# A change to a kernel

A Trainium2 kernel in Tile. Each change is traced through the code before it is run; then its result is given, and at the end why.

## The inputs

From the reference program:

~~~python
D_MODEL = 1024
BATCH = 1
SEQ = 4096
DEPTH = 1
N_MIXERS = 4
EPS = 1e-6
NEG = -1e30
BIG = 1e30
T5_BUCKETS = 32
T5_MAX_DIST = 128
ATTN_HEADS = 16
HEAD_DIM = D_MODEL // ATTN_HEADS
KV_HEADS = 4
GQA = ATTN_HEADS // KV_HEADS
Q_BLOCK = 128
SWA_WINDOW = 128
RWKV_HEAD = 64
RWKV_HEADS = D_MODEL // RWKV_HEAD
RWKV_LORA_W = 64
RWKV_LORA_A = 64
RWKV_GN_EPS = 64e-5
NSA_CMP_LEN = 32
NSA_CMP_STRIDE = 16
NSA_CMP_HIDDEN = 128
NSA_SEL_LEN = 64
NSA_TOPK = 16
NSA_WINDOW = 512
NSA_SEL_QCHUNK = 64
LRU_WIDTH = 1280
LRU_BLOCKS = 16
LRU_BLOCK = LRU_WIDTH // LRU_BLOCKS
LRU_C = 8.0
CONV_WIDTH = 4
kernel_name = "hybrid_swa_rwkv7_nsa_rglru_trunk"
~~~

The reference program's inputs, by name, type and shape:

~~~text
x: float32 [1, 4096, 1024]
t5_table: float32 [32, 16]
norm_g: float32 [1, 1024]
final_g: float32 [1024]
a_w_in: float32 [1, 1024, 2560]
a_sinks: float32 [1, 16]
a_w_out: float32 [1, 1024, 1024]
b_mu: float32 [0, 6, 1024]
b_w_in: float32 [0, 1024, 4096]
b_w0: float32 [0, 1024]
b_w1: float32 [0, 1024, 64]
b_w2: float32 [0, 64, 1024]
b_a0: float32 [0, 1024]
b_a1: float32 [0, 1024, 64]
b_a2: float32 [0, 64, 1024]
b_k_k: float32 [0, 1024]
b_k_a: float32 [0, 1024]
b_r_k: float32 [0, 16, 64]
b_lnx_w: float32 [0, 1024]
b_lnx_b: float32 [0, 1024]
b_w_out: float32 [0, 1024, 1024]
c_w_in: float32 [0, 1024, 3632]
c_cmp_pos_k: float32 [0, 32, 64]
c_cmp_k_w1: float32 [0, 2048, 128]
c_cmp_k_w2: float32 [0, 128, 64]
c_cmp_pos_v: float32 [0, 32, 64]
c_cmp_v_w1: float32 [0, 2048, 128]
c_cmp_v_w2: float32 [0, 128, 64]
c_w_out: float32 [0, 1024, 1024]
d_w_in: float32 [0, 1024, 2560]
d_conv_w: float32 [0, 4, 1280]
d_conv_b: float32 [0, 1280]
d_gate_a_w: float32 [0, 16, 80, 80]
d_gate_a_b: float32 [0, 1280]
d_gate_x_w: float32 [0, 16, 80, 80]
d_gate_x_b: float32 [0, 1280]
d_lambda: float32 [0, 1280]
d_w_out: float32 [0, 1280, 1024]
~~~

## The kernel

This version passes the check below. Parts that the changes do not touch are left out, as marked.

~~~python
import math
from contextlib import ExitStack
import numpy as np
import concourse.bass as bass
import concourse.tile as tile
from concourse import mybir
from concourse._compat import with_exitstack
F32 = mybir.dt.float32
F16 = mybir.dt.float16
I32 = mybir.dt.int32
AF = mybir.ActivationFunctionType
OP = mybir.AluOpType
AX = mybir.AxisListType
T = 4096
D = 1024
H = 16
G = 4
HD = 64
P = 128
KC = D // P
TB = 256
NTB = T // TB
WIN = 128
BUCKETS = 32
MAX_DIST = 128
EPS = 1e-6
BIG = 1e34
SX = 2.0 ** 6
SW = 2.0 ** 6
SQ = 2.0 ** 4
SP = 2.0 ** 10
SY = 2.0 ** 2
SO = 2.0 ** 8
PROJ = SX * SW
SCORE = SQ * SQ * math.sqrt(HD)
YS = SY / (SQ * SP * 2.0 * PROJ)
# ... lines 37 to 48 left out
def tile_swa_block(ctx, tc, x, xt, t5, norm_g, final_g, w_q, w_kv, w_z, sinks, w_out, hot, out):
    nc = tc.nc
    NQ, NKV = H * HD, G * HD
    const = ctx.enter_context(tc.tile_pool(name="const", bufs=1))
    work = ctx.enter_context(tc.tile_pool(name="work", bufs=1))
    start = ExitStack()
    ramp = start.enter_context(tc.tile_pool(name="ramp", bufs=1))
    pools = {}
    def open_attn():
        start.close()
        pools["attn"] = ctx.enter_context(tc.tile_pool(name="attn", bufs=1, reuse_waits="tile"))
    def atile(shape, dt, tag, bufs):
# ... lines 61 to 67 stand in the diff
    nc.vector.memset(mhalf, -0.5)
# ... lines 69 to 84 stand in the diff
    RIGHT = ("11", "t1", "t2", "21", "t3", "22", "t4")
# ... lines 86 to 91 stand in the diff
    wqs = {n: dram.tile([P, 4, 2, 512], F16, name=f"wqs{n}") for n in range(NRES, 7)}
    wzs = {n: dram.tile([P, 4, 2, 512], F16, name=f"wzs{n}") for n in set(LEFT) | set(BLOCKS)}
    wos = {n: dram.tile([P, 4, 2, 512], F16, name=f"wos{n}") for n in set(RIGHT) | set(BLOCKS)}
    def split(hi, lo, f, scale):
        nc.scalar.activation(hi, f, AF.Copy, scale=scale)
        nc.vector.scalar_tensor_tensor(lo, f, scale, hi, op0=OP.mult, op1=OP.subtract)
    def load_kv(kc):
        st = work.tile([P, 512], F32, tag=("q00", "q01", "q10", "q11", "z00", "z01", "z10", "z11")[kc], name="wst",
                       bufs=1)
        nc.sync.dma_start(st, w_kv[kc * P:(kc + 1) * P, :])
        return st
    def load_pair(w, c, st):
# ... lines 104 to 106 left out
    def factor(name, left, st):
        def blk(i, j):
            return st[:, j - 1, (i - 1) * 512:i * 512] if left else st[:, i - 1, (j - 1) * 512:j * 512]
        if name[0] not in "st":
            return blk(int(name[0]), int(name[1]))
        dst, l, r, op = {"s1": ((2, 1), (2, 1), (2, 2), OP.add), "s2": ((2, 1), (2, 1), (1, 1), OP.subtract),
                         "s3": ((1, 1), (2, 2), (2, 1), OP.subtract), "s4": ((1, 2), (1, 2), (2, 1), OP.subtract),
                         "t1": ((1, 2), (1, 2), (1, 1), OP.subtract), "t2": ((1, 2), (2, 2), (1, 2), OP.subtract),
                         "t3": ((1, 1), (1, 2), (1, 1), OP.subtract), "t4": ((2, 1), (2, 1), (1, 2), OP.subtract)}[name]
        nc.gpsimd.tensor_tensor(blk(*dst), blk(*l), blk(*r), op=op)
        return blk(*dst)
    def g_of(name, left, c):
        return gs[:, 4 * int(name[1]) - 4 + c:4 * int(name[1]) - 3 + c] if left else SO
# ... lines 120 to 126 left out
    def plain_z(name, raw):
        w = work.tile([P, 4, 2, 512], F16, tag="ws", name="ws", bufs=3)
        for c in range(4):
            split(w[:, c, 0], w[:, c, 1], factor(name, True, raw[c]), g_of(name, True, c))
        WS["z", name] = w
        nc.scalar.dma_start(wzs[name], w)
    def plain_o(c):
# ... lines 134 to 136 left out
    def sums(w, c, left, to):
        st = work.tile([P, 2, D], F32, tag="xin", name="wst", bufs=1)
        load_pair(w, c, st)
        if left:
            for j in range(2):
                nc.scalar.activation(st[:, j, :], st[:, j, :], AF.Copy, scale=gs[:, 4 * j + c:4 * j + c + 1])
        for n, name in enumerate(LEFT if left else RIGHT):
            if name[0] in "st":
                to(n, name, c, factor(name, left, st))
    def sum_q(n, name, c, f):
        split(wq[n][:, c, 0], wq[n][:, c, 1], f, 1.0)
    def sum_z(n, name, c, f):
        to_dram(wzs[name], c, f, 1.0)
    def sum_o(n, name, c, f):
        to_dram(wos[name], c, f, SO)
    ji = const.tile([P, P], I32, name="ji")
    nc.gpsimd.iota(ji, pattern=[[1, P]], base=0, channel_multiplier=-1)
    ident = const.tile([P, P], F32, name="ident")
    nc.vector.tensor_scalar(ident, ji, 0.0, None, op0=OP.is_equal)
    own_m = const.tile([P, P], F16, name="own_m")
    nc.vector.tensor_scalar(own_m, ji, 0.0, None, op0=OP.is_ge)
    ij = const.tile([P, HD], I32, name="ij")
    for a in range(2):
        nc.gpsimd.iota(ij[a * HD:(a + 1) * HD], pattern=[[-1, HD]], base=0, channel_multiplier=1)
    sel = const.tile([P, HD], I32, name="sel")
    nc.vector.tensor_scalar(sel, ij, 0.0, None, op0=OP.is_ge)
    pre = const.tile([P, 2, P], F32, name="pre")
    nc.vector.memset(pre[:, 0, HD:], -BIG)
    nc.vector.memset(pre[:, 1, :HD], 0.0)
    for r in range(2):
# ... lines 167 to 182 stand in the diff
        for t in range(2):
            nc.tensor.transpose(p[:, t * P:(t + 1) * P], xs[tb, t].to_broadcast([P, P]), ident)
        rows[tb] = p
    def x_scale(tb, i):
        f = xf[tb, i]
        nc.vector.tensor_tensor(f, f, rows[tb][:, None, :].to_broadcast([P, 4, TB]), op=OP.mult)
    XB, XS = {}, {}
    def x_split(tb, i):
        d = work.tile([P, 4, 2, TB], F16, tag=f"xb{i}", name="xb", bufs=1)
# ... lines 192 to 203 stand in the diff
        XS[tb, n] = d
    PASSES = ((0, 0), (0, 1), (1, 0))
    def right_x(tb, name, kc, xi):
        if name[0] == "t":
            return XS[tb, name][:, kc, xi, :]
        i, t = int(name[0]) - 1, int(name[1]) - 1
        return XB[tb, i][:, kc, xi, t * P:(t + 1) * P]
    WS = {}
    def load_s(key, name, src):
        WS[key, name] = work.tile([P, 4, 2, 512], F16, tag="ws", name="ws", bufs=3)
        nc.sync.dma_start(WS[key, name], src)
    def stream(key, name):
        return lambda kc, wi: WS[key, name][:, kc, wi, :]
    def left_q(name):
        n = LEFT.index(name)
        return (lambda kc, wi: wq[n][:, kc, wi, :]) if n < NRES else stream("q", name)
    def left_q_plain(name):
        return lambda kc, wi: wq[HOME[name]][:, kc, wi, :]
    def left_z(name):
        return stream("z", name)
    def product_t(tb, left, right, p, place, fresh):
        for c in range(4):
            k = 0
            for kc in range(4):
                for wi, xi in PASSES:
                    nc.tensor.matmul(place(p, c), left(kc, wi)[:, c * P:(c + 1) * P], right_x(tb, right, kc, xi),
# ... lines 230 to 232 left out
    def place_q(p, c):
        return p.rearrange("p (b s c i) -> p b c s i", b=2, s=2, c=2)[:, c // 2, c % 2]
    def place_z(p, c):
# ... lines 236 to 238 left out
    def proj_k(tb, gp, p):
        k = 0
        for kc in range(KC):
            for wi, xi in PASSES:
                nc.tensor.matmul(p[:, gp * TB:(gp + 1) * TB], wkv[:, kc, wi, gp * P:(gp + 1) * P], xx(tb, xi, kc),
                                 start=k == 0, stop=k == 23)
                k += 1
    Q, V, Z = {}, {}, {}
    K = const.tile([P, 2, 2, 2, P + TB], F16, name="K")
    nc.vector.memset(K[:, :, :, :, TB:], 0.0)
    def copy_m(p, scale):
        m = work.tile([P, 512], F32, tag="mc", name="mc", bufs=4)
        nc.scalar.activation(m, p, AF.Copy, scale=scale)
        return m
    def add_m(p, m):
        c = work.tile([P, 512], F32, tag="cc", name="cc", bufs=2)
        nc.vector.tensor_tensor(c, p, m, op=OP.add)
        return c
    def add_mm(a, b):
        c = work.tile([P, 512], F32, tag="cc", name="cc", bufs=2)
        nc.gpsimd.tensor_tensor(c, a, b, op=OP.add)
        return c
    def done_q(tb, gp, t, f):
        q = work.tile([P, 2, 512], F16, tag=f"q{gp}{t}", name="q", bufs=1)
        for e in range(2):
            own, other = slice(e * HD, (e + 1) * HD), slice((1 - e) * HD, (2 - e) * HD)
# ... lines 265 to 280 stand in the diff
            for wi, xi in PASSES:
                nc.tensor.matmul(p[:, t * TB:(t + 1) * TB], xx(tb, xi, kc)[:, t * P:(t + 1) * P],
# ... lines 283 to 288 stand in the diff
        pv = p.rearrange("p (t f) -> p t f", t=2)
        f = work.tile([P, 2, NKV], F32, tag="vf", name="vf", bufs=2)
        VF[tb] = f
# ... lines 292 to 303 stand in the diff
        nc.vector.tensor_tensor(dv[:, :, 1, :], d, dv[:, :, 0, :], op=OP.subtract)
    def done_z(tb, gp, t, f):
        z = work.tile([P, 512], F32, tag=f"z{gp}{t}", name="z", bufs=1)
        nc.scalar.activation(z, f, AF.Tanh, scale=0.5 / PROJ)
        nc.vector.scalar_tensor_tensor(z, z, 1.0, f, op0=OP.add, op1=OP.mult)
        Z[tb, gp, t] = z
    bias = const.tile([P, H // 2, HD + P], F32, name="bias")
    sink = const.tile([P, G, 2, 2], F32, name="sink")
    gf = const.tile([P, D], F32, name="gf")
    def make_bias():
        th = const.tile([BUCKETS, H], F32, name="th")
        nc.sync.dma_start(th, t5)
        hb = work.tile([BUCKETS, 2 * WIN], F32, tag="mc", name="hb", bufs=4)
        nc.sync.dma_start(hb, hot)
        s1 = const.tile([P, H], F32, name="s1")
        nc.sync.dma_start(s1, bass.AP(tensor=sinks.tensor, offset=sinks.offset, ap=[[0, P], [1, H]]))
        pe = ps("tp", 2)
        nc.tensor.matmul(pe[:H, :2 * WIN], th, hb, start=True, stop=True)
        row = work.tile([H, 2 * WIN], F32, tag="cc", name="row", bufs=2)
        nc.vector.tensor_scalar(row, pe[:H, :2 * WIN], SCORE, None, op0=OP.mult)
        scr = dram.tile([H, HD, 2 * WIN], F32, name="scr")
        nc.sync.dma_start(scr, row[:, None, :].to_broadcast([H, HD, 2 * WIN]))
        for e in range(2):
            src = bass.AP(tensor=scr.tensor, offset=scr.offset + e * HD * 2 * WIN + HD - 1,
                          ap=[[2 * WIN - 1, HD], [2 * HD * 2 * WIN, H // 2], [1, HD + P]])
            nc.sync.dma_start(bias[e * HD:(e + 1) * HD], src)
        nc.sync.dma_start(gf, bass.AP(tensor=final_g.tensor, offset=final_g.offset, ap=[[0, P], [1, D]]))
# ... lines 331 to 344 stand in the diff
                lhs = q[:, e, (2 * hp + r) * P:(2 * hp + r + 1) * P]
                for hl in range(2):
                    k = K[:, e, hl, self.gp]
                    if r == 0:
                        rhs = k[:, self.t * P:self.t * P + 3 * HD]
                    else:
                        a = k[:, self.t * P + 3 * HD:self.t * P + 4 * HD]
# ... lines 352 to 403 stand in the diff
            self.pt[e] = w
            self.pm[e] = atile([P, 2, 512], F16, f"pm{e}", 1)
            nc.vector.tensor_tensor(self.pm[e].rearrange("p l (h q) -> p (l h) q", h=4),
# ... lines 407 to 413 stand in the diff
            else:
                todo = [(self.pt, V[tb] if t else V[tb - 1], 1 - t), (self.pm, DV[tb], t)]
            n = 3 * len(todo)
            k = 0
            for w, v, vt in todo:
                for vi, pi in PASSES:
                    for e in range(2):
                        g = 2 * self.gp + e
                        nc.tensor.matmul(o[e * HD:(e + 1) * HD, :], v[:, vt, vi, g * HD:(g + 1) * HD], w[e][:, pi],
                                         start=k == 0, stop=k == n - 1)
                    k += 1
            self.o = o
        def gate(self):
            y = atile([P, 512], F32, f"y{self.gp}{self.t}", 1)
            nc.vector.scalar_tensor_tensor(y, self.o, YS, Z[self.tb, self.gp, self.t], op0=OP.mult, op1=OP.mult)
            Y[self.tb, self.t, self.gp] = y
    Y = {}
    R = {}
    def load_r(tb):
        r = atile([P, 2, D], F32, "r", 1)
        for t in range(2):
            R[tb, t] = r[:, t, :]
# ... lines 436 to 450 stand in the diff
    def product_o(left, right, p, fresh):
        k = 0
        for c in range(4):
            for wi, yi in PASSES:
                nc.tensor.matmul(p, YO[left][:, yi, c * P:(c + 1) * P], right(c, wi), start=fresh and k == 0,
                                 stop=k == 11, skip_group_check=not fresh)
                k += 1
    def res(tb, t, eh):
        return R[tb, t][:, eh * 512:(eh + 1) * 512]
    CS = 1.0 / (SY * SO)
# ... lines 461 to 478 stand in the diff
        r0 = tb * TB + t * P
# ... lines 480 to 608 stand in the diff
    kv = [load_kv(kc) for kc in range(KC)]
    raw = {}
    for c in range(4):
        st = (work.tile([P, 2, D], F32, tag="ws", name="wst", bufs=3) if c < 3 else
              ramp.tile([P, 2, D], F32, tag="raw3", name="wst", bufs=1))
        raw["q", c] = load_pair(w_q, c, st)
    for c in range(3):
        raw["z", c] = load_pair(w_z, c, ramp.tile([P, 2, D], F32, tag=f"raw{c}", name="wst", bufs=1))
    for i in range(2):
        x_split(0, i)
        for kc in range(4 * i, 4 * i + 4):
            split(wkv[:, kc, 0], wkv[:, kc, 1], kv[kc], gs[:, kc:kc + 1])
    for name in BLOCKS:
        for c in range(4):
# ... lines 623 to 641 stand in the diff
    nc = bacc.Bacc("TRN2", target_bir_lowering=False, num_devices=1, dynamic_dma_scratch_size=1024)
    arrays, args = {}, []
    def give(name, a):
        a = np.ascontiguousarray(a)
        arrays[name] = a
        args.append(nc.dram_tensor(name, a.shape, mybir.dt.from_np(a.dtype), kind="ExternalInput").ap())
    def rows(a):
        return np.asarray(a, np.float32)
    x = rows(inputs["x"]).reshape(T, D)
    w = rows(inputs["a_w_in"]).reshape(D, -1)
    nq, nkv = H * HD, G * HD
    def heads(a):
        return a.reshape(D, 2, 2, H // G, HD).transpose(0, 1, 3, 2, 4).reshape(D, nq)
    give("in_x", x)
    give("in_xt", x.reshape(NTB, TB, KC, P).transpose(0, 3, 2, 1))
# ... lines 657 to 662 left out
    give("in_wo", rows(inputs["a_w_out"]).reshape(2, 2, H // G, HD, D).transpose(0, 2, 1, 3, 4).reshape(nq, D))
    give("in_hot", one_hot_buckets())
    args.append(nc.dram_tensor("out_0", (T, D), F32, kind="ExternalOutput").ap())
# ... lines 666 to 668 left out
    return np.asarray(r.results[0]["out_0"]).reshape(1, T, D)
~~~

## The check

Each version is built for the chip and then run in the instruction-level simulator with its race detector on. The run must end, and the outputs must be finite and agree with the reference within bounds. A version can fail by a data race, a semaphore race, a deadlock, NaN or inf, wrong values, a read of memory that it has not written, or a refusal by the build. The simulator fills memory that was never written with NaN and refuses most reads of bytes that still belong to an earlier tile. Tile gives a tile its slot at its first write; tiles of one tag take their slots in the order in which the code first writes them, while other ready work may be reordered; a deadlock over slots is found when the kernel is built. The race detector takes semaphore waits and drains, with what follows from them, as order. Queue order serves between TensorE's matmuls and transposes, except in the row-tile case below; on another engine it does not order a compute instruction's write after an earlier compute instruction's read, whatever the distance. It also counts as data races, when nothing orders them, two engines on one PSUM bank and 32-partition quadrant, reads included; two matmuls from different row tiles of one tiling mode into one bank and quadrant; and two Pool instructions in which different Q7 cores both read or both write the same 16 partitions, the cores being counted from each operand's start partition. A wait on an engine's compute instruction covers its earlier compute instructions. Most reads of SBUF or PSUM bytes last written under another tensor's name are refused, padding included.

## Change 1, to the kernel above

~~~diff
--- before.py
+++ after.py
@@ -61,7 +61,7 @@
         return pools["attn"].tile(shape, dt, tag=tag, name=tag, bufs=bufs)
     psum = ctx.enter_context(tc.tile_pool(name="psum", bufs=1, space=bass.MemoryType.PSUM))
     dram = ctx.enter_context(tc.tile_pool(name="dram", bufs=1, space=bass.MemoryType.DRAM))
-    def ps(tag, bufs, shape=(P, 512), dt=F32):
+    def ps(tag, bufs=1, shape=(P, 512), dt=F32):
         return psum.tile(list(shape), dt, tag=tag, name=tag, bufs=bufs)
     gs = const.tile([P, KC], F32, name="gs")
     mhalf = const.tile([P, 1], F32, name="mhalf")
@@ -69,16 +69,18 @@
     warm = const.tile([P, 1], F32, name="warm")
     nc.scalar.activation(warm, mhalf, AF.Square)
     xin, xf = {}, {}
-    def load_x(tb):
+    def load_xin(tb):
         xi = work.tile([P, 2, D], F32, tag="xin", name="xin", bufs=1)
         for t in range(2):
             xin[tb, t] = xi[:, t, :]
             r0 = tb * TB + t * P
             nc.sync.dma_start(xin[tb, t], x[r0:r0 + P, :])
+    def load_xf(tb):
         for i in range(2):
             xf[tb, i] = work.tile([P, 4, TB], F32, tag="xf", name="xf", bufs=2)
             nc.sync.dma_start(xf[tb, i], xt[tb, :, 4 * i:4 * i + 4, :])
-    load_x(0)
+    load_xin(0)
+    load_xf(0)
     nc.scalar.dma_start(gs, norm_g.rearrange("(c p) -> p c", p=P))
     ORDER = (("11", "X"), ("s1", "Z"), ("s2", "X"), ("12", "W"), ("s3", "X"), ("s4", "Z"), ("22", "X"))
     LEFT = ("11", "s1", "s2", "12", "s3", "s4", "22")
@@ -86,6 +88,7 @@
     PLAIN = {"q": 2, "z": 3, "o": 3}
     BLOCKS = ("11", "12", "21", "22")
     NRES = 6
+    STATIC = 75
     HOME = {"11": 0, "21": 1, "22": 2, "12": 3}
     wq = [const.tile([P, 4, 2, 512], F16, name=f"wq{n}") for n in range(NRES)]
     wkv = const.tile([P, KC, 2, 512], F16, name="wkv")
@@ -167,16 +170,19 @@
         nc.vector.tensor_scalar(pre[:, r, r * HD:(r + 1) * HD], ij, 0.0, -BIG, op0=OP.is_lt, op1=OP.mult)
     nc.vector.tensor_scalar(gs, gs, SW, None, op0=OP.mult)
     xs = {}
-    def junk():
-        return work.tile([P, D], F16, tag="op", name="junk", bufs=4)
-    def x_norm(tb, t):
-        rs = work.tile([P, 1], F32, tag="rs", name="rs", bufs=2)
-        nc.scalar.activation(junk(), xin[tb, t], AF.Square, accum_out=rs)
-        ms = work.tile([P, 1], F32, tag="ms", name="ms", bufs=2)
-        nc.vector.tensor_scalar(ms, rs, 1.0 / (D * SX * SX), EPS / (SX * SX), op0=OP.mult, op1=OP.add)
-        rr = work.tile([P, 1], F32, tag="rr", name="rr", bufs=2)
+    sq = {}
+    def x_square(tb, t):
+        sq[tb, t] = work.tile([P, 1], F32, tag="rs", name="rs", bufs=2)
+        nc.scalar.activation(xin[tb, t], xin[tb, t], AF.Square, accum_out=sq[tb, t])
+    def power(s, scale, eps, tag):
+        ms = work.tile([P, 1], F32, tag=tag + "ms", name="ms", bufs=2)
+        nc.vector.tensor_scalar(ms, s, scale, eps, op0=OP.mult, op1=OP.add)
+        rr = work.tile([P, 1], F32, tag=tag + "rr", name="rr", bufs=2)
         nc.gpsimd.tensor_tensor(rr, ms, mhalf, op=OP.pow)
-        xs[tb, t] = rr
+        return rr
+    def x_factor(tb):
+        for t in range(2):
+            xs[tb, t] = power(sq.pop((tb, t)), 1.0 / (D * SX * SX), EPS / (SX * SX), "x")
     rows = {}
     def x_row(tb):
         p = ps("tp", 2)[:, 0:TB]
@@ -192,12 +198,15 @@
         nc.scalar.activation(d[:, :, 0, :], xf[tb, i], AF.Copy)
         nc.vector.tensor_tensor(d[:, :, 1, :], xf[tb, i], d[:, :, 0, :], op=OP.subtract)
         XB[tb, i] = d
+    def x_blk(tb, i, j):
+        return xf[tb, i - 1][:, :, (j - 1) * P:j * P]
+    SUM = {"t1": ((1, 2), (1, 2), (1, 1)), "t2": ((1, 2), (2, 2), (1, 2)),
+           "t3": ((1, 1), (1, 2), (1, 1)), "t4": ((2, 1), (2, 1), (1, 2))}
     def x_sum(tb, n):
-        b = {(i, j): xf[tb, i - 1][:, :, (j - 1) * P:j * P] for i in (1, 2) for j in (1, 2)}
-        dst, l, r = {"t1": ((1, 2), (1, 2), (1, 1)), "t2": ((1, 2), (2, 2), (1, 2)),
-                     "t3": ((1, 1), (1, 2), (1, 1)), "t4": ((2, 1), (2, 1), (1, 2))}[n]
-        s = b[dst]
-        nc.gpsimd.tensor_tensor(s, b[l], b[r], op=OP.subtract)
+        dst, l, r = (x_blk(tb, *b) for b in SUM[n])
+        nc.gpsimd.tensor_tensor(dst, l, r, op=OP.subtract)
+    def x_sum_split(tb, n):
+        s = x_blk(tb, *SUM[n][0])
         d = work.tile([P, 4, 2, P], F16, tag=f"x{n}", name="xs", bufs=1)
         nc.scalar.activation(d[:, :, 0, :], s, AF.Copy)
         nc.vector.tensor_tensor(d[:, :, 1, :], s, d[:, :, 0, :], op=OP.subtract)
@@ -265,16 +274,16 @@
             nc.scalar.activation(q[own, e], f[own], AF.Copy, scale=SQ / PROJ)
             nc.vector.scalar_tensor_tensor(q[other, e], f[own], SQ / PROJ, q[own, e], op0=OP.mult, op1=OP.subtract)
         Q[tb, gp, t] = q
-    def evac_k(tb, p):
-        nc.vector.tensor_copy(K[:, :, :, :, 0:P], K[:, :, :, :, TB:])
+    def evac_k(tb, p, e):
+        if e == 0:
+            nc.vector.tensor_copy(K[:, :, :, :, 0:P], K[:, :, :, :, TB:])
         pv = p.rearrange("p (g t) -> p g t", g=2)
-        for e in range(2):
-            own, other = slice(e * HD, (e + 1) * HD), slice((1 - e) * HD, (2 - e) * HD)
-            hi, lo = (K[own, e, hl, :, P:] for hl in range(2))
-            nc.scalar.activation(hi, pv[own], AF.Copy, scale=SQ / PROJ)
-            nc.vector.scalar_tensor_tensor(lo, pv[own], SQ / PROJ, hi, op0=OP.mult, op1=OP.subtract)
-            nc.scalar.activation(K[other, e, 0, :, P:], pv[own], AF.Copy, scale=SQ / PROJ)
-            nc.vector.tensor_copy(K[other, e, 1, :, P:], lo)
+        own, other = slice(e * HD, (e + 1) * HD), slice((1 - e) * HD, (2 - e) * HD)
+        hi, lo = (K[own, e, hl, :, P:] for hl in range(2))
+        nc.scalar.activation(hi, pv[own], AF.Copy, scale=SQ / PROJ)
+        nc.vector.scalar_tensor_tensor(lo, pv[own], SQ / PROJ, hi, op0=OP.mult, op1=OP.subtract)
+        nc.scalar.activation(K[other, e, 0, :, P:], pv[own], AF.Copy, scale=SQ / PROJ)
+        nc.vector.tensor_copy(K[other, e, 1, :, P:], lo)
     def proj_v(tb, t, p):
         k = 0
         for kc in range(KC):
@@ -283,6 +292,7 @@
                                  wkv[:, kc, wi, NKV:], start=k == 0, stop=k == 23)
                 k += 1
     VF, DV = {}, {}
+    DF = {}
     def evac_v(tb, p):
         v = work.tile([P, 2, 2, NKV], F16, tag="v", name="v", bufs=2)
         V[tb] = v
@@ -292,12 +302,17 @@
         nc.scalar.activation(f, pv, AF.Copy, scale=SQ / PROJ)
         nc.scalar.activation(v[:, :, 0, :], pv, AF.Copy, scale=SQ / PROJ)
         nc.vector.scalar_tensor_tensor(v[:, :, 1, :], pv, SQ / PROJ, v[:, :, 0, :], op0=OP.mult, op1=OP.subtract)
+    def diff_v(tb):
+        f = VF[tb]
         d = work.tile([P, 2, NKV], F32, tag="mc", name="df", bufs=4)
         if tb:
             nc.gpsimd.tensor_tensor(d[:, 0], f[:, 0], VF[tb - 1][:, 1], op=OP.subtract)
         else:
             nc.gpsimd.tensor_copy(d[:, 0], f[:, 0])
         nc.gpsimd.tensor_tensor(d[:, 1], f[:, 1], f[:, 0], op=OP.subtract)
+        DF[tb] = d
+    def split_dv(tb):
+        d = DF.pop(tb)
         dv = work.tile([P, 2, 2, NKV], F16, tag="dv", name="dv", bufs=2)
         DV[tb] = dv
         nc.scalar.activation(dv[:, :, 0, :], d, AF.Copy)
@@ -331,14 +346,17 @@
         s4 = s1.rearrange("p (g c e) -> p g c e", g=G, c=2)
         for e in range(2):
             for r in range(2):
-                nc.vector.tensor_scalar(sink[e * HD:(e + 1) * HD, :, r, :], s4[e * HD:(e + 1) * HD, :, :, e], SCORE,
+                nc.vector.tensor_scalar(sink[e * HD:(e + 1) * HD, :, r, :], s4[e * HD:(e + 1) * HD, :, :, e], -1.0,
                                         None, op0=OP.mult)
     class Pair:
         def __init__(self, tb, gp, t):
             self.tb, self.gp, self.t = tb, gp, t
             self.first = tb == 0 and t == 0
-            self.s, self.pt, self.pm = {}, {}, {}
-        def scores(self, e, r):
+            self.s, self.pt, self.pm, self.c = {}, {}, {}, None
+        def scores(self, e):
+            for r in range(2):
+                self.half(e, r)
+        def half(self, e, r):
             q = Q[self.tb, self.gp, self.t]
             s = ps("s", 2, (P, 2, 256))
             for hp in range(2):
@@ -352,52 +370,51 @@
                         rhs = bass.AP(tensor=a.tensor, offset=a.offset, ap=[a.ap[0], [-HD, 3], [1, HD]])
                     nc.tensor.matmul(s[:, hp, 0:3 * HD], lhs, rhs, start=hl == 0, stop=hl == 1)
             self.s[e, r] = s
-        def post(self, e, r):
-            g, s = 2 * self.gp + e, self.s.pop((e, r))
-            if e == 0 and r == 0:
-                self.c = atile([P, 8, P], F32, "c", 2)
+        def post(self, e):
+            g = 2 * self.gp + e
+            if not self.c:
+                self.c = atile([P, 8, P + 1], F32, "c", 2)
                 self.m = work.tile([P, 8], F32, tag="m", name="m", bufs=3)
-            dst, src = (s[:, :, 0:HD], s[:, :, 2 * HD:3 * HD]) if r == 0 else (s[:, :, 2 * HD:3 * HD], s[:, :, 0:HD])
-            nc.vector.copy_predicated(dst, sel[:, None, :].to_broadcast([P, 2, HD]), src)
-            for hp in range(2):
-                u = 4 * e + 2 * r + hp
-                b = bias[:, 2 * g + hp, (1 - r) * HD:(1 - r) * HD + P]
-                sv = s[:, hp, r * HD:r * HD + P]
+                self.l = work.tile([P, 8], F32, tag="l", name="l", bufs=3)
+                sk = sink[:, 2 * self.gp:2 * self.gp + 2].rearrange("p g r c -> p (g r c)")
+                nc.gpsimd.tensor_copy(self.c[:, :, P], sk)
+            for r in range(2):
+                s = self.s.pop((e, r))
+                dst, src = s[:, :, 0:HD], s[:, :, 2 * HD:3 * HD]
+                if r:
+                    dst, src = src, dst
+                nc.vector.copy_predicated(dst, sel[:, None, :].to_broadcast([P, 2, HD]), src)
+                for hp in range(2):
+                    u = 4 * e + 2 * r + hp
+                    b = bias[:, 2 * g + hp, (1 - r) * HD:(1 - r) * HD + P]
+                    sv = s[:, hp, r * HD:r * HD + P]
+                    cu = self.c[:, u, :P]
+                    if self.first:
+                        nc.vector.tensor_tensor(cu, sv, b, op=OP.add)
+                        sv, b = cu, pre[:, r, :]
+                    nc.vector.tensor_tensor_reduce(out=cu, in0=sv, in1=b, scale=-1.0 / SCORE,
+                                                   scalar=sink[:, g, r, hp:hp + 1], op0=OP.add, op1=OP.min,
+                                                   accum_out=self.m[:, u:u + 1])
+        def exps(self, e):
+            for u in range(4 * e, 4 * e + 4):
                 cu = self.c[:, u, :]
-                if self.first:
-                    nc.vector.tensor_tensor(cu, sv, b, op=OP.add)
-                    sv, b = cu, pre[:, r, :]
-                nc.vector.tensor_tensor_reduce(out=cu, in0=sv, in1=b, scale=1.0, scalar=-3e38, op0=OP.add,
-                                               op1=OP.max, accum_out=self.m[:, u:u + 1])
-        def exps(self):
-            sk = sink[:, 2 * self.gp:2 * self.gp + 2].rearrange("p g r c -> p (g r c)")
-            mx = work.tile([P, 8], F32, tag="mx", name="mx", bufs=3)
-            nc.vector.tensor_tensor(mx, self.m, sk, op=OP.max)
-            nm = work.tile([P, 8], F32, tag="nm", name="nm", bufs=3)
-            nc.vector.tensor_scalar(nm, mx, -1.0 / SCORE, None, op0=OP.mult)
-            dd = work.tile([P, 8], F32, tag="dd", name="dd", bufs=3)
-            nc.vector.tensor_tensor(dd, sk, mx, op=OP.subtract)
-            l = work.tile([P, 8], F32, tag="l", name="l", bufs=3)
-            for u in range(8):
-                cu = self.c[:, u, :]
-                nc.scalar.activation(cu, cu, AF.Exp, bias=nm[:, u:u + 1], scale=1.0 / SCORE, accum_out=l[:, u:u + 1])
-            es = work.tile([P, 8], F32, tag="es", name="es", bufs=3)
-            nc.scalar.activation(es, dd, AF.Exp, scale=1.0 / SCORE)
-            self.l, self.es = l, es
-        def normalise(self):
-            ls = work.tile([P, 8], F32, tag="ls", name="ls", bufs=3)
-            nc.vector.tensor_tensor(ls, self.l, self.es, op=OP.add)
-            rl = work.tile([P, 8], F32, tag="rl", name="rl", bufs=3)
-            nc.vector.reciprocal(rl, ls)
-            for u in range(8):
-                cu = self.c[:, u, :]
-                nc.scalar.activation(cu, cu, AF.Copy, scale=rl[:, u:u + 1])
+                nc.scalar.activation(cu, cu, AF.Exp, bias=self.m[:, u:u + 1], scale=-1.0,
+                                     accum_out=self.l[:, u:u + 1])
+        def normalise(self, e):
+            rl = work.tile([P, 4], F32, tag="rl", name="rl", bufs=3)
+            nc.vector.reciprocal(rl, self.l[:, 4 * e:4 * e + 4])
+            for u in range(4):
+                cu = self.c[:, 4 * e + u, :P]
+                if u % 2:
+                    nc.scalar.activation(cu, cu, AF.Copy, scale=rl[:, u:u + 1])
+                else:
+                    nc.vector.tensor_scalar(cu, cu, rl[:, u:u + 1], None, op0=OP.mult)
         def turn(self, e):
             p = ps("tp", 2)
             pv = p.rearrange("p (h q) -> p h q", h=4)
             for u in range(4):
                 r, hp = divmod(u, 2)
-                nc.tensor.transpose(pv[:, 2 * hp:2 * hp + 2, r * HD:(r + 1) * HD], self.c[:, 4 * e + u, :], ident)
+                nc.tensor.transpose(pv[:, 2 * hp:2 * hp + 2, r * HD:(r + 1) * HD], self.c[:, 4 * e + u, :P], ident)
             w = atile([P, 2, 512], F16, f"pt{e}", 1)
             nc.scalar.activation(w[:, 0], p, AF.Copy, scale=SP)
             nc.vector.scalar_tensor_tensor(w[:, 1], p, SP, w[:, 0], op0=OP.mult, op1=OP.subtract)
@@ -407,7 +424,7 @@
                                     w.rearrange("p l (h q) -> p (l h) q", h=4),
                                     own_m[:, None, :].to_broadcast([P, 8, P]), op=OP.mult)
         def values(self):
-            o = ps("o", 1)
+            o = ps("o")
             tb, t = self.tb, self.t
             if self.first:
                 todo = [(self.pm, V[tb], 0)]
@@ -436,15 +453,13 @@
             r0 = tb * TB + t * P
             nc.sync.dma_start(R[tb, t], x[r0:r0 + P, :])
     YO = {}
+    YSUM = {"s1": ((1, 0), (1, 0), (1, 1), OP.add), "s2": ((1, 0), (1, 0), (0, 0), OP.subtract),
+            "s4": ((0, 1), (0, 1), (1, 0), OP.subtract), "s3": ((1, 0), (1, 1), (1, 0), OP.subtract)}
+    def sum_y(tb, name):
+        dst, l, r, op = YSUM[name]
+        nc.gpsimd.tensor_tensor(Y[(tb, *dst)], Y[(tb, *l)], Y[(tb, *r)], op=op)
     def split_y(tb, name):
-        if name[0] == "s":
-            dst, l, r, op = {"s1": ((1, 0), (1, 0), (1, 1), OP.add), "s2": ((1, 0), (1, 0), (0, 0), OP.subtract),
-                             "s3": ((0, 0), (1, 1), (1, 0), OP.subtract),
-                             "s4": ((0, 1), (0, 1), (1, 0), OP.subtract)}[name]
-            s = Y[(tb, *dst)]
-            nc.gpsimd.tensor_tensor(s, Y[(tb, *l)], Y[(tb, *r)], op=op)
-        else:
-            s = Y[tb, int(name[0]) - 1, int(name[1]) - 1]
+        s = Y[(tb, *YSUM[name][0])] if name in YSUM else Y[tb, int(name[0]) - 1, int(name[1]) - 1]
         YO[name] = work.tile([P, 2, 512], F16, tag="op", name="yo", bufs=4)
         nc.scalar.activation(YO[name][:, 0], s, AF.Copy)
         nc.vector.tensor_tensor(YO[name][:, 1], s, YO[name][:, 0], op=OP.subtract)
@@ -461,18 +476,15 @@
     def add_p(tb, t, eh, p):
         r = res(tb, t, eh)
         nc.vector.scalar_tensor_tensor(r, p, CS, r, op0=OP.mult, op1=OP.add)
-    def add_c(tb, t, eh, p):
+    def add_c(tb, t, eh, m):
         r = res(tb, t, eh)
-        nc.gpsimd.tensor_tensor(r, r, copy_m(p, CS), op=OP.add)
-    def out_norm(tb, t):
-        r = R[tb, t]
-        ss = work.tile([P, 1], F32, tag="ss", name="ss", bufs=2)
-        nc.scalar.activation(junk(), r, AF.Square, accum_out=ss)
-        ms = work.tile([P, 1], F32, tag="oms", name="oms", bufs=2)
-        nc.vector.tensor_scalar(ms, ss, 1.0 / D, EPS, op0=OP.mult, op1=OP.add)
-        rr = work.tile([P, 1], F32, tag="orr", name="orr", bufs=2)
-        nc.gpsimd.tensor_tensor(rr, ms, mhalf, op=OP.pow)
-        R[tb, t, "rr"] = rr
+        nc.gpsimd.tensor_tensor(r, r, m, op=OP.add)
+    def out_square(tb, t):
+        junk = work.tile([P, D], F16, tag="op", name="junk", bufs=4)
+        sq["o", tb, t] = work.tile([P, 1], F32, tag="ss", name="ss", bufs=2)
+        nc.scalar.activation(junk, R[tb, t], AF.Square, accum_out=sq["o", tb, t])
+    def out_factor(tb, t):
+        R[tb, t, "rr"] = power(sq.pop(("o", tb, t)), 1.0 / D, EPS, "o")
     def out_store(tb, t):
         r = R[tb, t]
         nc.vector.scalar_tensor_tensor(r, r, R[tb, t, "rr"], gf, op0=OP.mult, op1=OP.mult)
@@ -480,129 +492,172 @@
         nc.sync.dma_start(out[r0:r0 + P, :], r)
     SLOTS = 25
     total = SLOTS * (NTB + 1) + 30
-    first = [[] for _ in range(total)]
-    before = [[] for _ in range(total)]
-    main = [[] for _ in range(total)]
-    after = [[] for _ in range(total)]
-    def at(where, s, f, *a):
-        where[s].append(lambda: f(*a))
+    PHASES = ("bank", "attn", "sum", "split", "soft", "load", "main", "scores")
+    work_of = [{n: [] for n in PHASES} for _ in range(total)]
+    def at(phase, s, f, *a):
+        work_of[s][phase].append(lambda: f(*a))
     banks = {}
-    def filler(s, key, f, evac):
-        def go(a):
-            if a == 0:
-                banks[key] = ps("pj", 3)
-            f(a, banks[key])
-        at(main, s, go, 0)
-        at(main, s + 1, go, 1)
-        at(before, s + 2, lambda: evac(banks.pop(key)))
-    def chain(slots, key, f, steps):
+    def bank(key, name):
+        banks[key] = ps(f"p{name}")
+        return banks[key]
+    def filler(slots, key, name, f, evac):
+        at("main", slots[0], lambda: f(0, bank(key, name)))
+        at("main", slots[1], lambda: f(1, banks[key]))
+        for i, e in enumerate(evac):
+            at("bank", slots[1] + 1 + i, lambda e=e: e(banks[key]))
+    def chain(slots, key, names, f, steps):
         def go(n):
-            b = ORDER[n][1]
-            if n in (0, 1, 3):
-                banks[key, b] = ps("pj", 3)
-            f(n, banks[key, b])
+            b = "XZW".index(ORDER[n][1])
+            p = bank((key, b), names[b]) if n in (0, 1, 3) else banks[key, b]
+            f(n, p)
         for n, s in enumerate(slots):
-            at(main, s, go, n)
-            at(before, s + 1, lambda n=n: steps[n](banks[key, ORDER[n][1]]))
-    def chain_t(slots, tb, key, left, place, done):
+            at("main", s, go, n)
+            at("bank", s + 1, lambda n=n: steps[n](banks[key, "XZW".index(ORDER[n][1])]))
+    def chain_t(S, tb, key, names, left, place, done):
         keep = {}
-        def m(name):
+        k = key
+        def copy(name):
             return lambda p: keep.update({name: copy_m(p, 1.0)})
-        def u3(p):
-            done(tb, 1, 1, add_mm(copy_m(p, 1.0), keep["m5"]))
-        steps = [m("m1"), m("m5"), m("u2"), lambda p: done(tb, 0, 0, add_m(p, keep["m1"])), u3,
-                 lambda p: done(tb, 0, 1, add_m(p, keep["u2"])), lambda p: done(tb, 1, 0, p)]
-        chain(slots, (key, tb),
+        def add(name, m):
+            return lambda p: keep.update({name: add_m(p, keep[m])})
+        steps = [copy("m1"), copy("m5"), copy("u2"), add("11", "m1"), copy("u3"), add("12", "u2"),
+                 lambda p: done(tb, 1, 0, p)]
+        chain(S[k], (key, tb), names,
               lambda n, p: product_t(tb, left(LEFT[n]), RIGHT[n], p, place, n in (0, 1, 3)), steps)
-    def plain(slots, key, f, done):
-        slots = list(slots) + [slots[-1]]
+        at("sum", S[k + "p22"], lambda: keep.update({"22": add_mm(keep["u3"], keep["m5"])}))
+        for gp, t in ((0, 0), (0, 1), (1, 1)):
+            at("split", S[f"{k}s{gp + 1}{t + 1}"], lambda gp=gp, t=t: done(tb, gp, t, keep[f"{gp + 1}{t + 1}"]))
+    def plain(slots, key, names, f, done):
         for b, (i, j) in enumerate(((1, 1), (1, 2), (2, 1), (2, 2))):
             def go(k, b=b, i=i, j=j):
                 if k == 1:
-                    banks[key, b] = ps("pj", 3)
+                    bank((key, b), names[b])
                 f(i, j, k, banks[key, b], k == 1)
             for k in (1, 2):
-                at(main, slots[2 * b + k - 1], go, k)
-            at(before, slots[2 * b + 1] + 1, lambda b=b, i=i, j=j: done(i - 1, j - 1, banks[key, b]))
-    def plain_t(slots, tb, key, left, place, done):
-        plain(slots, (key, tb),
+                at("main", slots[2 * b + k - 1], go, k)
+            at("bank", slots[2 * b + 1] + 1, lambda b=b, i=i, j=j: done(i - 1, j - 1, banks[key, b]))
+    def plain_t(slots, tb, key, names, left, place, done):
+        plain(slots, (key, tb), names,
               lambda i, j, k, p, fresh: product_t(tb, left(f"{i}{k}"), f"{k}{j}", p, place, fresh),
               lambda gp, t, p: done(tb, gp, t, p))
-    PLAN = {"q": range(0, 7), "k": 7, "v": 9, "z": range(11, 18), "pairs": (11, 17, 23, 29), "out": range(43, 50)}
-    FIRST = dict(PLAN, k=0, v=2, q=range(4, 11), z=range(11, 18), pairs=(18, 22, 27, 31))
-    LAST = dict(PLAN, pairs=(11, 14, 17, 20), out=range(31, 38))
-    for tb in range(NTB):
+    STEADY = {
+        "q": (0, 1, 3, 5, 6, 4, 9), "k": (7, 8), "v": (10, 12), "z": (11, 13, 14, 15, 17, 16, 20),
+        "o": (43, 44, 46, 48, 49, 47, 52),
+        "qplain": (0, 1, 2, 3, 4, 5, 6, 6), "zplain": (11, 13, 14, 15, 16, 17, 20, 20),
+        "oplain": (43, 44, 46, 47, 48, 49, 50, 50),
+        "qp22": 12, "qs11": 7, "qs12": 12, "qs22": 13, "vd": 14, "dv": 19,
+        "zp22": 20, "zs11": 17, "zs12": 29, "zs22": 29,
+        "op": (49, 47, 52, 53), "on": (53, 55), "om": (54, 57), "os": (55, 58), "res": 40,
+        "ysum": {"s1": 40, "s2": 43, "s4": 44, "s3": 46},
+        "ysplit": {"11": 40, "s1": 41, "12": 43, "s2": 44, "s4": 45, "s3": 47, "22": 49},
+        "yplain": {"11": 40, "12": 41, "21": 44, "22": 45},
+        "pairs": {(0, 0): (11, 12, 14, 15, 20, 13, 14, 17, 20, 22, 24, 25),
+                  (1, 0): (17, 18, 21, 26, 28, 20, 21, 23, 24, 26, 30, 31),
+                  (0, 1): (22, 23, 25, 30, 33, 24, 25, 27, 29, 32, 35, 38),
+                  (1, 1): (26, 27, 31, 34, 36, 30, 31, 33, 34, 36, 38, 39)},
+        "xload": 5, "xq": (11, 12), "xm": 13, "xr": 14, "xscale": (15, 17), "xsplit": (16, 19),
+        "xsum": {"t1": 17, "t2": 23, "t3": 25, "t4": 26}, "xsumsplit": {"t1": 22, "t2": 24, "t3": 26, "t4": 28},
+    }
+    SHORT = (0, 1, 2, 3, 5, 2, 3, 4, 5, 7, 8, 9)
+    def moved(pairs, by):
+        return {p: tuple(s + d for s in v) for (p, v), d in zip(pairs.items(), by)}
+    FIRST = dict(STEADY, k=(0, 1), v=(2, 3), qplain=(4, 5, 6, 7, 8, 9, 10, 10), vd=5, dv=6,
+                 zplain=(11, 12, 13, 14, 15, 16, 17, 17), xload=8, pairs=moved(STEADY["pairs"], (7, 5, 4, 2)))
+    LAST = dict(STEADY, vd=13, dv=15, zs12=18, zp22=19, zs22=20,
+                pairs={p: tuple(s + d for d in SHORT) for p, s in zip(STEADY["pairs"], (11, 14, 17, 20))},
+                o=(31, 32, 33, 35, 36, 34, 37), op=(32, 33, 34, 37), on=(37, 38), om=(37, 38), os=(38, 39), res=28,
+                ysum={"s1": 30, "s2": 31, "s4": 32, "s3": 33},
+                ysplit={"11": 29, "s1": 30, "12": 31, "s2": 31, "s4": 32, "s3": 34, "22": 34})
+    def block(tb):
         s0 = SLOTS * tb
-        plan = {0: FIRST, NTB - 1: LAST}.get(tb, PLAN)
-        slots = [s0 + s for s in plan["q"]]
-        if tb < PLAIN["q"]:
-            plain_t(slots, tb, "q", left_q_plain, place_q, done_q)
+        plan = {0: FIRST, NTB - 1: LAST}.get(tb, STEADY)
+        def there(v):
+            if isinstance(v, dict):
+                return {k: there(a) for k, a in v.items()}
+            return tuple(s0 + s for s in v) if isinstance(v, tuple) else s0 + v
+        S = {k: there(v) for k, v in plan.items()}
+        isplain = {n: tb < m for n, m in PLAIN.items()}
+        if isplain["q"]:
+            plain_t(S["qplain"], tb, "q", "cabc" if tb == 0 else "abca", left_q_plain, place_q, done_q)
         else:
             for n in range(NRES, 7):
-                at(before, slots[n] - 3, load_s, "q", LEFT[n], wqs[n])
-            chain_t(slots, tb, "q", left_q, place_q, done_q)
-        filler(s0 + plan["k"], ("k", tb), lambda a, p, tb=tb: proj_k(tb, a, p), lambda p, tb=tb: evac_k(tb, p))
-        filler(s0 + plan["v"], ("v", tb), lambda a, p, tb=tb: proj_v(tb, a, p), lambda p, tb=tb: evac_v(tb, p))
-        slots = [s0 + s for s in plan["z"]]
-        if tb < PLAIN["z"]:
-            for b, s in zip(BLOCKS, (-4, -3, 0, 2)):
+                at("load", S["q"][n] - 4, load_s, "q", LEFT[n], wqs[n])
+            chain_t(S, tb, "q", "abc", left_q, place_q, done_q)
+        filler(S["k"], ("k", tb), "a" if tb == 0 else "b", lambda a, p: proj_k(tb, a, p),
+               [lambda p, e=e: evac_k(tb, p, e) for e in range(2)])
+        filler(S["v"], ("v", tb), "b" if tb == 0 else "c", lambda a, p: proj_v(tb, a, p), [lambda p: evac_v(tb, p)])
+        at("sum", S["vd"], diff_v, tb)
+        at("split", S["dv"], split_dv, tb)
+        if isplain["z"]:
+            slots = S["zplain"]
+            for b, s in zip(BLOCKS, (slots[0] - 4, slots[0] - 3, slots[4] - 4, slots[5] - 4)):
                 if tb:
-                    at(before, slots[0] + s, load_s, "z", b, wzs[b])
-            plain_t(slots, tb, "z", left_z, place_z, done_z)
+                    at("load", s, load_s, "z", b, wzs[b])
+            plain_t(slots, tb, "z", "abca" if tb == 0 else "baba", left_z, place_z, done_z)
         else:
-            for n in range(7):
-                at(before, slots[n] - 4, load_s, "z", LEFT[n], wzs[LEFT[n]])
-            chain_t(slots, tb, "z", left_z, place_z, done_z)
-        for (gp, t), s in zip(((0, 0), (1, 0), (0, 1), (1, 1)), plan["pairs"]):
+            for n, s in enumerate(S["z"]):
+                at("load", s - 4, load_s, "z", LEFT[n], wzs[LEFT[n]])
+            chain_t(S, tb, "z", "bac", left_z, place_z, done_z)
+        for (gp, t), (sc0, po0, ex0, no0, tu0, sc1, po1, ex1, no1, tu1, va, ga) in S["pairs"].items():
             pr = Pair(tb, gp, t)
-            s += s0
-            for i, (e, r) in enumerate(((0, 0), (1, 0), (0, 1), (1, 1))):
-                at(after, s + i // 2 * 2, pr.scores, e, r)
-                at(first, s + i // 2 * 2 + 1, pr.post, e, r)
-            at(first, s + 3, pr.exps)
-            at(first, s + 5, pr.normalise)
-            at(first, s + 7, pr.turn, 0)
-            at(first, s + 8, pr.turn, 1)
-            at(first, s + 10, pr.values)
-            at(first, s + 10, pr.gate)
-        out0 = s0 + plan["out"][0]
-        slots = range(out0, out0 + 7)
-        if tb < PLAIN["o"]:
-            for n, b in enumerate(("11", "21", "12", "22") * 2):
-                at(before, out0 + n - 3, load_s, ("o", n), b, wos[b])
-            for b, s in zip(BLOCKS, (-2, -1, 2, 3)):
-                at(before, out0 + s, split_y, tb, b)
-            plain(slots, ("o", tb),
+            for e, (sc, po, ex, no, tu) in enumerate(((sc0, po0, ex0, no0, tu0), (sc1, po1, ex1, no1, tu1))):
+                at("scores", sc, pr.scores, e)
+                at("attn", po, pr.post, e)
+                at("soft", ex, pr.exps, e)
+                at("soft", no, pr.normalise, e)
+                at("attn", tu, pr.turn, e)
+            at("attn", va, pr.values)
+            at("attn", ga, pr.gate)
+        if isplain["o"]:
+            slots = S["oplain"]
+            for n, (b, s) in enumerate(zip(("11", "21", "12", "22") * 2, slots)):
+                at("load", s - 4, load_s, ("o", n), b, wos[b])
+            for b, s in S["yplain"].items():
+                at("split", s, split_y, tb, b)
+            plain(slots, ("o", tb), "cbac" if tb + 1 < PLAIN["z"] else "cabc",
                   lambda i, j, k, p, fresh: product_o(f"{i}{k}", stream(("o", 4 * i + 2 * j + k - 7), f"{k}{j}"), p,
                                                       fresh),
-                  lambda t, eh, p, tb=tb: add_p(tb, t, eh, p))
+                  lambda t, eh, p: add_p(tb, t, eh, p))
         else:
-            for n in range(7):
-                at(before, out0 + n - 4, load_s, "o", RIGHT[n], wos[RIGHT[n]])
-                at(before, out0 + n - 2, split_y, tb, LEFT[n])
-            steps = [lambda p, tb=tb: add_c(tb, 0, 0, p), lambda p, tb=tb: add_c(tb, 1, 1, p),
-                     lambda p, tb=tb: add_c(tb, 0, 1, p), lambda p, tb=tb: add_p(tb, 0, 0, p),
-                     lambda p, tb=tb: add_c(tb, 1, 1, p), lambda p, tb=tb: add_p(tb, 0, 1, p),
-                     lambda p, tb=tb: add_p(tb, 1, 0, p)]
-            chain(slots, ("o", tb),
-                  lambda n, p: product_o(LEFT[n], stream("o", RIGHT[n]), p, n in (0, 1, 3)), steps)
-        at(before, out0 - 3, load_r, tb)
+            for n, s in enumerate(S["o"]):
+                at("load", s - 4, load_s, "o", RIGHT[n], wos[RIGHT[n]])
+            for n, s in S["ysum"].items():
+                at("sum", s, sum_y, tb, n)
+            for n, s in S["ysplit"].items():
+                at("split", s, split_y, tb, n)
+            keep = {}
+            def copy(name):
+                return lambda p: keep.update({name: copy_m(p, CS)})
+            steps = [copy(0), copy(1), copy(2), lambda p: add_p(tb, 0, 0, p), copy(3), lambda p: add_p(tb, 0, 1, p),
+                     lambda p: add_p(tb, 1, 0, p)]
+            chain(S["o"], ("o", tb), "cab", lambda n, p: product_o(LEFT[n], stream("o", RIGHT[n]), p, n in (0, 1, 3)),
+                  steps)
+            for i, (t, eh) in enumerate(((0, 0), (1, 1), (0, 1), (1, 1))):
+                at("sum", S["op"][i], lambda i=i, t=t, eh=eh: add_c(tb, t, eh, keep[i]))
+        at("load", S["res"], load_r, tb)
         for t in range(2):
-            at(before, out0 + 6 + t, out_norm, tb, t)
-            at(before, out0 + 7 + t, out_store, tb, t)
+            at("soft", S["on"][t], out_square, tb, t)
+            at("soft", S["om"][t], out_factor, tb, t)
+            at("split", S["os"][t], out_store, tb, t)
         if tb + 1 < NTB:
-            at(before, s0 + (6 if tb else 10), load_x, tb + 1)
+            at("load", S["xload"], load_xin, tb + 1)
+            at("load", S["xload"], load_xf, tb + 1)
             for t in range(2):
-                at(before, s0 + (9 if tb else 11), x_norm, tb + 1, t)
-            at(before, s0 + 11, x_row, tb + 1)
+                at("soft", S["xq"][t], x_square, tb + 1, t)
+            at("soft", S["xm"], x_factor, tb + 1)
+            at("attn", S["xr"], x_row, tb + 1)
             for i in range(2):
-                at(before, s0 + 12 + i, x_scale, tb + 1, i)
-            for s, f, a in ((14, x_split, 0), (16, x_sum, "t1"), (18, x_split, 1), (19, x_sum, "t2"), (21, x_sum, "t3"),
-                            (23, x_sum, "t4")):
-                if f is x_split or tb + 1 >= min(PLAIN["q"], PLAIN["z"]):
-                    at(before, s0 + s, f, tb + 1, a)
+                at("split", S["xscale"][i], x_scale, tb + 1, i)
+                at("split", S["xsplit"][i], x_split, tb + 1, i)
+            if tb + 1 >= min(PLAIN["q"], PLAIN["z"]):
+                for n in SUM:
+                    at("sum", S["xsum"][n], x_sum, tb + 1, n)
+                    at("split", S["xsumsplit"][n], x_sum_split, tb + 1, n)
+    for tb in range(NTB):
+        block(tb)
     for t in range(2):
-        x_norm(0, t)
+        x_square(0, t)
+    x_factor(0)
     x_row(0)
     for i in range(2):
         x_scale(0, i)
@@ -623,19 +678,24 @@
             plain_q(name, c, raw["q", c])
     raw["z", 3] = load_pair(w_z, 3, ramp.tile([P, 2, D], F32, tag="raw3", name="wst", bufs=1))
     for n, name in enumerate(BLOCKS):
-        at(before, (6, 7, 9, 11)[n], lambda name=name: plain_z(name, [raw["z", c] for c in range(4)]))
-    at(before, 8, make_bias)
-    at(first, 18, open_attn)
-    at(before, 12, lambda: nc.sync.dma_start(wqs[6], wq[HOME["22"]]))
+        at("split", (6, 7, 9, 11)[n], lambda name=name: plain_z(name, [raw["z", c] for c in range(4)]))
+    at("load", 8, make_bias)
+    work_of[18]["bank"].insert(0, open_attn)
+    at("load", 12, lambda: nc.sync.dma_start(wqs[6], wq[HOME["22"]]))
     for c in range(4):
-        at(before, (18, 22, 25, 28)[c], plain_o, c)
-        at(before, SLOTS + (10, 13, 16, 19)[c], sums, w_q, c, True, sum_q)
-        at(before, 2 * SLOTS + (10, 13, 16, 19)[c], sums, w_z, c, True, sum_z)
-        at(before, 3 * SLOTS + (10, 13, 16, 19)[c], sums, w_out, c, False, sum_o)
-    for s in range(total):
-        for fs in (first[s], before[s], main[s], after[s]):
-            for f in fs:
-                f()
+        at("split", (18, 22, 25, 28)[c], plain_o, c)
+        at("soft", SLOTS + (13, 17, 21, 25)[c], sums, w_q, c, True, sum_q)
+        at("soft", 2 * SLOTS + (13, 17, 21, 25)[c], sums, w_z, c, True, sum_z)
+        at("soft", 3 * SLOTS + (13, 17, 21, 25)[c], sums, w_out, c, False, sum_o)
+    def emit(slots):
+        for s in slots:
+            for n in PHASES:
+                for f in work_of[s][n]:
+                    f()
+    emit(range(STATIC))
+    with tc.manual_schedule(engines={mybir.EngineType.PE, mybir.EngineType.Activation, mybir.EngineType.DVE,
+                                     mybir.EngineType.Pool}):
+        emit(range(STATIC, total))
 def kernel(**inputs):
     import concourse.bacc as bacc
     from concourse.bass_utils import run_bass_kernel_spmd
~~~

### Trace

1. The hunks, in the diff's order.
   - `ps` gets `bufs=1`; `load_x` becomes `load_xin` (tag "xin") and `load_xf` (tag "xf"); `STATIC = 75` is new.
   - `x_norm` becomes `x_square` (in place on `xin`, tag "rs"), `power` and `x_factor`.
   - `x_sum` loses its split to `x_sum_split` (tags x{n}); `evac_k` takes `e`; `diff_v` and `split_dv` are cut out of `evac_v`.
   - `sink` is scaled by -1.0 instead of `SCORE`. `c` grows to [P, 8, P + 1], 2 slots. `post`, `exps` and `normalise` are rewritten per `e`.
   - `YSUM`/`sum_y` leave `split_y`, and s3 now writes (1,0). `add_c` takes a copied tile. `out_norm` becomes `out_square` and `out_factor`.
   - PSUM tag "pj" (3) becomes "pa", "pb", "pc" (1 each). The slot table STEADY is new, FIRST and LAST are rewritten, and there are eight phases per slot.
   - Slots from 75 on are emitted under `tc.manual_schedule` for PE, Activation, DVE and Pool.

2. PSUM count: pa, pb, pc (3), "s" 2, "tp" 2, "o" 1. That is 8 banks, all there are.

3. Do the single-buffer banks overlap in steady state? In slots relative to one block:
   - q has X=a (0 to 9, evacuated 10), Z=b (1, 4, evacuated 5) and W=c (5, evacuated 6).
   - k has b at 7, 8 with evacuations at 9 and 10. v has c at 10, 12, evacuated 13.
   - z has X=b from 11 to 21, Z=a from 13 to 17 and W=c at 15, 16.
   - The previous block's o has X=c from 18 to slot 3 of the next block, Z=a from 19 to 23 and W=b at 23, 24.
   
   Each new first write comes after the last evacuation. The plain variants "abca", "baba", "cbac" and "cabc" fit too: for o(1), a is written at 23, after z leaves it at 21.

4. Is the softmax still right? `scale=-1.0 / SCORE` makes c = -(score). `op1=OP.min` starting from `sink` = -s gives m = -max(score, s). Exp with `scale=-1.0` and `bias=m` gives exp(score - max). Column P holds -s, so `accum_out` already includes the sink term. The index u = 4e + 2r + hp matches "p (g r c)". `rl` holds four columns and u runs 0 to 3. The values agree with the old form.

5. Does s3's new destination lose s2? Order in STEADY: sum s1 40, s2 43, s4 44, s3 46; split s2 44. s4 reads Y(1,0) as s2 at 44, and the s2 split is at 44, both before 46. In LAST: s2 sum and split at 31, s4 sum 32, s3 sum 33. Both tables keep the values.

6. "mc" has 4 slots. At slot 15 the live tiles are z m1, z m5, df and z u2, which is 4. At bank 19 they are m5, df, u3 and keep[0], again 4. At bank 20 df is gone and keep[1] comes. The tag is full but not exceeded.

7. "ws" has 3 slots, and loads run four slots ahead. Allocation order q6 z0 z1 z2 z3 z5 z4 o0 o1 z6 o2 o5 o3 o4 o6 equals the order of use on PE, so a late load only waits for an earlier matmul.

8. "c" has 2 slots. Pair (1,1) first writes it at attn 27, while pair (1,0) is read by `turn(0)` at 28 and pair (0,1) is live from 23 to 33. So Pool and DVE at 27 wait for PE transposes emitted at 28. Those need `normalise(0)` at soft 26, already ahead, and PE work of slots 26 and 27 needs nothing from DVE or Pool after the blocked point. This forward wait has no cycle.

9. "r" has one slot: `r = atile([P, 2, D], F32, "r", 1)`, covering both t. STEADY has `"res": 40`, and the previous block's stores `"os": (55, 58)` fall at relative 30 and 33. They are over before 40, so steady blocks are clean.

10. LAST sets `res=28`. With s0 = 375, `load_r(15)` is emitted in slot 403. Block 14 has s0 = 350 and STEADY times: `out_factor(14,1)` in slot 407, phase "soft"; `out_store(14,1)` in slot 408, phase "split". So tile 15 of "r" cannot get its slot until the store of 408 has read tile 14. Can the load simply be late? SP is not in the manual set, so the load itself may be put off behind that store.

11. What on the manual engines needs R[15] before 408? LAST has `op=(32, 33, 34, 37)`, so `add_c(15, 0, 0, keep[0])` is emitted in slot 407, phase "sum", as `nc.gpsimd.tensor_tensor(r, r, m, op=OP.add)`. It reads R[15, 0], which must have been loaded. PHASES puts "sum" before "soft", so on Pool it stands ahead of `nc.gpsimd.tensor_tensor(rr, ms, mhalf, op=OP.pow)` from `out_factor(14, 1)` of the same slot.

12. The chain closes. Pool's `add_c(15,0,0)` waits for the load of R[15]. That load waits for the release of tile 14, hence for `out_store(14, 1)`. The store's DVE multiply reads `R[14, 1, "rr"]`, and that is written by the Pool `pow` behind `add_c` on Pool. Slots 407 and 408 lie past `STATIC`, where Pool is among the engines whose order is fixed. The old plan had block 14's `out_store` at relative 25 and 26 and `load_r` at 28, so no such loop existed.

13. Is there a way out? The two t halves share one tile, so releasing t = 0 at slot 405 does not help. The copied `keep[0]` is ready at bank 407, so only R[15] is missing. No line gives "r" a second slot.

14. Remaining places. The "op" tag in LAST peaks at 4 (11, s1, 12, s2 at slot 31). The `x_split` at 16 for plain z waits for matmuls at 20, but that lies in the freely scheduled part. `to_dram` and `plain_o` are left out of the print; nothing rests on them.

15. Weighing: values, banks and the other tags close. Step 12 is a cycle on every schedule that keeps Pool in written order, and a slot deadlock is found at build time. The one uncertainty is how strictly `manual_schedule` holds Pool's order. The forecast is a deadlock in the last block.

Verdict before the run: it deadlocks (chance of passing: 10 in 100).

### Result

The version deadlocked.

~~~text
DeadlockException: Deadlock detected!
Tile r_23630 (needed by I-23631, InstDMACopy from kernel.py::454) is waiting for a slot of tag 'r' (without tag= or offset=, a tile's tag is its name) of pool 'attn' (bufs=1); all of that tag's slots are held by r_22980.
If the tiles on a line above must be live at the same time, raise bufs= for their tag or give some of them another tag.
  line 726, in kernel: with tile.TileContext(nc, schedule_with_timeline_sim=True) as tc:
~~~

## Trying a fix

Steps 10 to 12 found this: r_23630 is block 15's "r" tile, wanted by its load at 403, and r_22980 is block 14's. LAST's `op` starting at 32 set it off; R[15] must first be needed on Pool only after slot 408.

~~~diff
--- before.py
+++ after.py
@@ -566,5 +566,5 @@
     LAST = dict(STEADY, vd=13, dv=15, zs12=18, zp22=19, zs22=20,
                 pairs={p: tuple(s + d for d in SHORT) for p, s in zip(STEADY["pairs"], (11, 14, 17, 20))},
-                o=(31, 32, 33, 35, 36, 34, 37), op=(32, 33, 34, 37), on=(37, 38), om=(37, 38), os=(38, 39), res=28,
+                o=(31, 32, 33, 35, 36, 34, 37), op=(34, 34, 34, 37), on=(37, 38), om=(37, 38), os=(38, 39), res=28,
                 ysum={"s1": 30, "s2": 31, "s4": 32, "s3": 33},
                 ysplit={"11": 29, "s1": 30, "12": 31, "s2": 31, "s4": 32, "s3": 34, "22": 34})
~~~

The first three `add_c` of block 15 now stand in slot 409, behind the `pow` of 407 and the store of 408, and the first `add_p` comes at 410, so the cycle opens. Three copies wait in "mc", which has 4 slots, and `out_square(15, 0)` at relative 37 still follows every sum into its half. No space is added. A race or fault hidden by the failed build is the main risk. Chance of passing: 85 in 100.

The patched version passed the check.

The run confirms that the build now finishes and the check passes; the patched version was not run on a chip. The patch cures the fault and gives up only the earlier slots of two sums: the first moves from 407 to 409 and the second from 408 to 409, while the third already stood in 409. "only after slot 408" is too strict: behind the `pow` of 407 is enough, so "sum" of 408 would do. By the code, `om` of block 14 moved from 57 to 56 would also open the cycle.

## Why change 1 failed

The deciding rule comes from the code: one slot of a tag, and a written order fixed on Pool by `manual_schedule`. Whatever on Pool feeds the old tile's last reader has to stand there before the new tile's first use. The last reader itself is on another engine, and there it must not stand behind work that waits for that use.

Before change 1 two things protected these lines: the stores were written before the load, and no engine's order was fixed.

On a chip. The build stops while the instructions are being ordered, so no program exists and nothing reaches a chip.

The trace in hindsight. The forecast was right. Steps 10 to 12 decided it, and their slots and phases hold when recounted.

Step 15's doubt, how strictly `manual_schedule` holds Pool's order, is settled by the result as far as this cycle needs it. The patched version also settles that the forward wait on tag "c" in step 8 and the full tags in steps 6 and 14 do not stop the build. The trace named no second fault, and none showed. It rested nothing on `to_dram` or `plain_o`, which are left out.

To carry over. When a change fixes an engine's written order and gives a loop trip its own slot table, compare that table with the previous trip's for every tag whose slots can all be held, single-slot tags first. On each engine with a fixed order, whatever runs there of the old tile's last reader and of all that this reader waits for must come before the first instruction there that waits, directly or through others, for the new tile.
